# A change to a kernel

A Trainium2 kernel in raw Bass. Each change is traced through the code before it is run; then its result is given, and at the end why.

## The inputs

From the reference program:

~~~python
D_MODEL = 1024
BATCH = 1
SEQ = 512
DEPTH = 1
D_MIX = D_MODEL
CONV_CH = D_MIX // 2
CONV_WIDTH = 31
FOX_HEADS = 8
FOX_HEAD_DIM = 64
FOX_WIDTH = FOX_HEADS * FOX_HEAD_DIM
Q_BLOCK = 128
N_MEM = 256
MEM_HEADS = 4
MEM_HEAD_DIM = 128
MEM_INNER = MEM_HEADS * MEM_HEAD_DIM
D_FF = 4 * D_MODEL
EPS = 1e-6
NEG_INF = -1e30
IN_COLS = 2 * CONV_CH + 3 * FOX_WIDTH + FOX_HEADS
DEPTH_2 = 2
N_MIXERS = 2
N_MLA_LAYERS = (DEPTH_2 + 1) // N_MIXERS
N_HYENA_LAYERS = DEPTH_2 // N_MIXERS
MLA_HEADS = 8
QK_NOPE_DIM = 128
QK_ROPE_DIM = 64
V_HEAD_DIM = 128
Q_LORA_RANK = 384
KV_LORA_RANK = 256
MLA_IN_DIM = Q_LORA_RANK + KV_LORA_RANK + QK_ROPE_DIM
ROPE_THETA = 10000.0
HYENA_ORDER = 2
HYENA_EMB_DIM = 33
HYENA_FILTER_WIDTH = 64
HYENA_FAST_DECAY = 0.3
HYENA_SLOW_DECAY = 1.5
HYENA_TARGET = 1e-2
SHORT_CONV_WIDTH = 3
D_FF_2 = 2816
FFN_CONV_WIDTH = 3
NORM_EPS = 1e-5
RMS_EPS = 1e-6
DEEPNORM_ALPHA = (2.0 * DEPTH_2) ** 0.25
DEEPNORM_BETA = (8.0 * DEPTH_2) ** -0.25
def setup_inputs(seed=0):
    out = dict(first_inputs(seed))
    for name, value in second_inputs(seed + 1).items():
        if name != "x":
            out[name + "_2"] = value
    return out
def setup_inputs(seed=0):
    import zlib
    import numpy as np
    out = dict(_drawn_inputs(seed))
    spreads = {}
    factors = {'mla_g_q_2': 8.0,
     'mla_g_kv_2': 8.0,
     'hy_freq_2': 4.566,
     'hy_d_bias_2': 4.884,
     'ln1_b_2': 2.675}
    for name, (base, spread) in spreads.items():
        noise = np.random.default_rng([zlib.crc32(name.encode()), seed]).standard_normal(out[name].shape)
        drawn = base * np.exp(spread * noise) if base else spread * noise
        out[name] = __import__('jax').numpy.asarray(drawn.astype(out[name].dtype))
    for name, factor in factors.items():
        out[name] = (out[name] * factor).astype(out[name].dtype)
    return out
~~~

## The kernel

This version passes the check below. Parts that the changes do not touch are left out, as marked.

~~~python
from contextlib import ExitStack
import numpy as np
import concourse.bass as bass
from concourse import mybir
F = mybir.dt.float32
R = mybir.dt.float32r
I32 = mybir.dt.int32
ALU = mybir.AluOpType
ACT = mybir.ActivationFunctionType
AX = mybir.AxisListType.X
S = 512
D = 1024
# ... lines 13 to 22 left out
MLA_SCALE = float(192.0 ** -0.5)
# ... lines 24 to 37 left out
CHUNKS = [
    ("dft_cs", 0, 2048), ("dft_kx", 0, 256), *[("win_ag", i, 2048) for i in range(4)], *[("win_v", i, 2048) for i in range(2)],
    *[("win_qk", i, 2048) for i in range(4)], *[("w_mk", i, 2048) for i in range(2)],
    *[("w_out", i, 2048) for i in range(4)],
# ... lines 42 to 51 stand in the diff
for _o in range(2):
    CHUNKS += [("dft_z", 0, 2048), ("dft_i", 0, 2048)]
CHUNKS += [("hy_o", i, 2048) for i in range(4)]
CHUNKS += [("up2_1", i, 2048) for i in range(22)] + [("down2_1", i, 2048) for i in range(11)]
CH = {}
# ... lines 57 to 62 left out
    def then_inc(self, sem, n):
        return self
QUIET = Quiet()
class Values:
# ... lines 67 to 70 left out
    def up(self, sem, *names, by=1):
        n = self.count[id(sem)] = self.count.get(id(sem), 0) + by
        for name in names:
            self.value[name] = (sem, n)
        return sem, by
    def now(self, sem):
        return sem, self.count.get(id(sem), 0)
    def at(self, *name):
        if not self.final:
            return None, 0
        return self.value[name]
class Lane:
    def __init__(self, eng):
        self.eng, self.passed = eng, {}
    def wait_ge(self, sem, value):
        if self.eng is None or self.passed.get(id(sem), 0) >= value:
            return
        self.eng.wait_ge(sem, value)
        self.passed[id(sem)] = value
    def mm(self, out, lhs, rhs, start, stop, shared=False):
        if self.eng is None:
            return QUIET
        if shared:
            return self.eng.matmul(out, lhs, rhs, start=start, stop=stop, skip_group_check=True)
        return self.eng.matmul(out, lhs, rhs, start=start, stop=stop)
    def mm3(self, out, lh, ll, rh, rl, start, stop, shared=False):
        self.mm(out, ll, rh, start, False, shared)
        self.mm(out, lh, rl, False, False, shared)
        return self.mm(out, lh, rh, False, stop, shared)
    def turn(self, out, src, ident):
        return QUIET if self.eng is None else self.eng.transpose(out, src, ident)
    def act(self, out, src, fn, scale=1.0, bias=0.0, total=None):
        if self.eng is None:
            return QUIET
        if total is not None:
            return self.eng.activation(out, src, fn, bias=bias, scale=scale, accum_out=total)
        if fn == ACT.Copy:
            return self.eng.activation(out, src, fn, scale=scale)
        return self.eng.activation(out, src, fn, scale=scale, bias=bias)
    def copy(self, out, src, scale=1.0):
        return self.act(out, src, ACT.Copy, scale)
    def tt(self, out, a, b, op):
        return QUIET if self.eng is None else self.eng.tensor_tensor(out, a, b, op)
    def ts(self, out, a, s1, s2, o1, o2=None):
        if self.eng is None:
            return QUIET
        if s2 is None:
            return self.eng.tensor_scalar(out, a, s1, None, o1)
        return self.eng.tensor_scalar(out, a, s1, s2, o1, o2)
# ... lines 120 to 123 left out
    def low(self, out, src, high):
        return self.tt(out, src, high.bitcast(F), ALU.subtract)
    def recip(self, out, src):
        return QUIET if self.eng is None else self.eng.reciprocal(out, src)
    def rmax(self, out, src):
        return QUIET if self.eng is None else self.eng.reduce_max(out, src, AX)
# ... lines 130 to 137 left out
        self.n, self.order, self.slot, self.before = n, [], {}, {}
    def add(self, *name):
        k = len(self.order)
        self.slot[name] = k % self.n
        self.before[name] = self.order[k - self.n] if k >= self.n else None
        self.order.append(name)
def temporaries():
    ring = Ring(4)
# ... lines 146 to 159 left out
    for n in range(32):
        ring.add("up", n)
    for n in range(8):
        ring.add("y3", n)
    for n in range(5):
# ... lines 165 to 177 stand in the diff
                ring.add("fu", d // 2, n)
        if d == 2:
            for n in range(24):
                ring.add("hy", n)
# ... lines 182 to 194 left out
def build(nc, t):
    es = ExitStack()
    BASE = 16512
    def sb(name, kb, shape, dt=F):
        return nc.alloc_sbuf_tensor_at(name, shape, dt, offset=BASE + int(kb * 1024))
    def sem(name):
        return es.enter_context(nc.semaphore(name))
    with es:
        psum = [es.enter_context(nc.psum_tensor(f"ps{i}", [128, 512], F)) for i in range(8)]
        acc, act_tile, dve_tile, pool_tile = sem("acc"), sem("act_tile"), sem("dve_tile"), sem("pool_tile")
        w_high, w_low, w_low2 = sem("w_high"), sem("w_low"), sem("w_low2")
        w_land = [sem(f"w_land{i}") for i in range(2)]
        kd_stored = [sem(f"kd_stored{i}") for i in range(16)]
        kb_land = [sem("kb_land0"), sem("kb_land1")]
# ... lines 209 to 215 stand in the diff
        V = Values()
        up, at, now = V.up, V.at, V.now
        ring = temporaries()
# ... lines 219 to 223 left out
        PAR = sb("PAR", 72, [128, NPC])
        IDT = sb("IDT", 75, [128, 128])
# ... lines 226 to 231 stand in the diff
        A = 90
        FW = sb("FW", A, [64, 4096])
# ... lines 234 to 287 left out
        Y2 = sb("Y2", A + 32, [128, 8, 512])
        Y3 = sb("Y3", A + 32, [128, 8, 512])
        MID = sb("MID", A + 32, [128, 32, 512])
        MRH = [sb(f"MRH{i}", A + 96 + 2 * i, [128, 512], R) for i in range(5)]
        MRL = [sb(f"MRL{i}", A + 106 + 2 * i, [128, 512], R) for i in range(5)]
        CQF = sb("CQF", A + 60, [128, 6, 512])
        CQH = sb("CQH", A + 32, [128, 3, 512], R)
        CQL = sb("CQL", A + 38, [128, 3, 512], R)
        CVH = sb("CVH", A + 44, [128, 2, 512], R)
        CVL = sb("CVL", A + 48, [128, 2, 512], R)
        KRH = sb("KRH", A + 52, [128, 512], R)
        KRL = sb("KRL", A + 54, [128, 512], R)
        CS = sb("CS", A + 56, [128, 512])
        SN = sb("SN", A + 58, [128, 512])
        POSI = sb("POSI", A + 88, [128, 512], I32)
        ANG = sb("ANG", A + 90, [128, 512])
        AN2 = sb("AN2", A + 92, [128, 512])
# ... lines 305 to 312 stand in the diff
        V2L = sb("V2L", A + 84, [128, 4, 256], R)
        PA = sb("PA", A + 88, [128, 4, 512])
        PAH = sb("PAH", A + 96, [128, 4, 512], R)
        PAL = sb("PAL", A + 104, [128, 4, 512], R)
        QRS = sb("QRS", A + 112, [128, 512])
        PADB = [sb(f"PAD{i}", A + 76 + 2.25 * i, [128, 514]) for i in range(4)]
        VG = [sb(f"VG{i}", A + 32 + 16 * i, [128, 8, 512]) for i in range(3)]
# ... lines 320 to 325 left out
        KB = [sb(f"KB{i}", 8 * i, [128, 2048]) for i in range(2)]
# ... lines 327 to 333 left out
        def bank(*group):
            return psum[bank_of[group]]
        def tmp(*name):
            return TMP[ring.slot[name]]
        def blk(i):
            return slice(128 * i, 128 * i + 128)
# ... lines 340 to 350 left out
        def tensor_program(pe):
            turn, held, tenant, begun = [0], set(), [None] * 8, set()
            def open_bank(*group, hold=False):
                while turn[0] % 8 in held:
                    turn[0] += 1
                i = turn[0] % 8
                turn[0] += 1
                if hold:
                    held.add(i)
                if tenant[i] is not None:
                    pe.wait_ge(*at("free", *tenant[i]))
                tenant[i] = group
                bank_of[group] = i
                return psum[i]
# ... lines 365 to 379 left out
            def column_sum(parts, nb=4):
                for group, ap, need, freed, done in parts:
                    ps = bank(*group) if group in begun else open_bank(*group, hold=True)
                    pe.wait_ge(*at(*need))
# ... lines 384 to 387 left out
                    if freed and done:
                        ins.then_inc(*up(acc, ("tf", *freed), done))
                    elif freed:
                        ins.then_inc(*up(acc, ("tf", *freed)))
                    elif done:
                        ins.then_inc(*up(acc, done))
                    if done:
                        close(*group)
            def spread(*group, slot, nb=4):
                ps = open_bank(*group)
                pe.wait_ge(*at("col", *group))
                for b in range(nb):
                    ins = pe.mm(ps[:, blk(b)], SM[:, slot + b:slot + b + 1].to_broadcast([128, 128]), IDT[:],
                                b == 0, b == nb - 1, shared=True)
                ins.then_inc(*up(acc, group))
            def total(*group, ap, need):
# ... lines 404 to 410 stand in the diff
                    return pe.mm3(ps[:], wh[:, col:col + 128], wl[:, col:col + 128], *operand(k), k == 0, k == KT - 1)
                for c, n in enumerate(chunks):
                    wh, wl = chunk(n)
                    if c == 0 and head:
                        ps = [open_bank(group, base + m, hold=True) for m in range(MT)]
                        for k in range(KT):
                            for m in range(MT):
                                ins = step(ps[m], m, k, wh, wl)
                                if k == KT - 1:
                                    ins.then_inc(*up(acc, (group, base + m), *[("w_used", n)] * (m == MT - 1)))
# ... lines 421 to 423 left out
                            if between and k < KT - 1:
                                between(k)
                    else:
                        for m in range(MT):
                            g = base + c * MT + m
# ... lines 429 to 434 stand in the diff
            def feat(k):
                return HH[:, k, :], HL[:, k, :]
            for l in range(3):
                ps = open_bank("mlp", l)
# ... lines 439 to 445 left out
                pe.mm(ps[0:64, :], lhs, rhs, True, True).then_inc(*up(acc, ("mlp", l)))
            def make_h(sgn, o, c, rb):
                for q in (rb, 2 + rb):
# ... lines 449 to 452 left out
                    pe.mm3(ps[:], H3H[:, blk(q)], H3L[:, blk(q)], WPH[:, w:w + 512], WPL[:, w:w + 512],
                           True, True).then_inc(*up(acc, ("h", sgn, o, q, c)))
            def spectrum(n, o, kind, part, nm, between=None):
                wh, wl = chunk(n)
                for c in range(2):
                    for m in range(nm):
                        ps = open_bank("sp", o, kind, m, c)
                        for kt in range(2):
                            col = kt * 128 * nm + 128 * m + 1024 * part
# ... lines 462 to 511 left out
            for c, n in enumerate(CH["win_v"]):
                wh, wl = chunk(n)
# ... lines 514 to 522 left out
            def qk_tile(n):
                if n >= 8:
                    return
                wh, wl = chunk(CH["win_qk"][n // 2])
# ... lines 527 to 612 left out
            for c, n in enumerate(CH["w_mv"]):
                wh, wl = chunk(n)
# ... lines 615 to 623 left out
            def mem_q(n):
                w = CH["w_mq"][n // 2]
                wh, wl = chunk(w)
                ps = open_bank("mq", n)
                for k in range(8):
                    col = (2 * k + n % 2) * 128
# ... lines 630 to 673 left out
            def down(group, chunks, after):
                ps = [open_bank(group, m) for m in range(8)]
                def step(m, k, kk, wh, wl):
                    col = kk * 1024 + 128 * m
# ... lines 678 to 680 left out
                for c, n in enumerate(chunks[:-1]):
                    wh, wl = chunk(n)
                    for kk in range(2):
# ... lines 684 to 686 left out
                        ins.then_inc(*up(acc, (group, "used", k), *[("w_used", n)] * kk))
                wh, wl = chunk(chunks[-1])
                for m in range(8):
                    for kk in range(2):
                        ins = step(m, 2 * len(chunks) - 2 + kk, kk, wh, wl)
                    ins.then_inc(*up(acc, (group, m), *[("w_used", chunks[-1])] * (m == 7)))
                    if after:
# ... lines 694 to 721 stand in the diff
                    ps = open_bank("kn", p, m)
                    for k in range(2):
                        col = k * 512 + m * 128
                        pe.wait_ge(*at("cvn", k))
                        ins = pe.mm3(ps[:], wh[:, col:col + 128], wl[:, col:col + 128], CVH[:, k, :], CVL[:, k, :],
                                     k == 0, k == 1)
                    ins.then_inc(*up(acc, ("kn", p, m)))
            def mla_v(p):
# ... lines 730 to 753 stand in the diff
                    for i in range(4):
                        pe.wait_ge(*at("lp", h, i))
                        ins = pe.turn(ps[:, blk(i)], PA[:, i, blk(j)], IDT[:])
                    ins.then_inc(*up(acc, ("lt", h, j)))
            def mla_pv(h):
# ... lines 759 to 769 stand in the diff
            for p in range(4):
                mla_t(2 * p)
                mla_s(2 * p + 1)
                mla_pv(2 * p)
# ... lines 774 to 779 stand in the diff
                mla_pv(2 * p + 1)
# ... lines 781 to 812 left out
            for o in range(2):
                n = CH["dft_z"][o]
                wh, wl = chunk(n)
                for m in range(4):
                    for part in range(2):
                        odd = 2 * (part ^ (m // 2))
                        for c in range(2):
                            ps = open_bank("zf", o, m, part, c)
                            for kt in range(2):
                                col = kt * 1024 + 256 * m + 128 * part
# ... lines 823 to 829 left out
                wh, wl = chunk(n)
                def istep(m, k):
                    part, mf = k % 2, k // 2
                    h = part ^ (mf // 2)
                    col = 256 * (4 * part + mf)
# ... lines 835 to 854 left out
        def scalar_program(act):
            done = [0]
            def weights(n):
                while done[0] <= min(n, len(CHUNKS) - 1):
                    i = done[0]
                    done[0] += 1
                    cols, s = CHUNKS[i][2], i % 2
                    act.wait_ge(*at("w_land", i))
                    if i >= 2:
                        act.wait_ge(*at("w_used", i - 2))
                    act.copy(WH[s][:, 0:cols], W32[s][:, 0:cols]).then_inc(*up(w_high, ("w_high", i)))
            def out(*names):
                return up(act_tile, *names)
            def high(dst, src, name, scale=1.0):
                act.copy(dst, src, scale).then_inc(*out((*name, "hi")))
# ... lines 870 to 952 left out
            def root(sums, slot, eps, nb=4):
                act.wait_ge(*at(*sums))
                act.act(SM[:, slot:slot + nb], bank(*sums)[:, 0:nb], ACT.Sqrt, 1.0, par(eps)).then_inc(
                    *out(("root", *sums), ("free", *sums)))
# ... lines 957 to 1122 left out
            def mem_exp(h):
                for i in range(4):
                    need = [("mt", h - 1, 1)] if h else []
# ... lines 1126 to 1180 left out
            act.act(SN[:], ANG[:], ACT.Sin).then_inc(*out(("sine",)))
            act.act(AN2[:], ANG[:], ACT.Abs).then_inc(*out())
            act.wait_ge(*now(act_tile))
            act.act(CS[:], AN2[:], ACT.Sin, -1.0, par("halfpi")).then_inc(*out(("cosine",)))
            roots_next()
            def q_high(n):
                act.wait_ge(*at("nqt", n))
# ... lines 1188 to 1246 stand in the diff
                    if h:
                        act.wait_ge(*at("lo", h - 1))
                    high(PAH[:, j, :], bank("lt", h, j)[:], ("lpt", h, j))
# ... lines 1250 to 1257 stand in the diff
                mla_turned(2 * p)
# ... lines 1259 to 1266 stand in the diff
                mla_out(2 * p + 1)
                if p < 3:
                    mla_v(p + 1)
            def deep(d, n):
                for k in {3: (0,), 4: (1, 2), 5: (3, 4), 6: (5, 6), 7: (7,)}.get(n, ()):
                    act.wait_ge(*at("cx", d, k))
                    act.wait_ge(*at("tf", *ring.before["dc", d, k]))
                    act.act(tmp("dc", d, k)[:], X[:, k, :], ACT.Square, ROOT_D).then_inc(*out(("dcq", d, k)))
            def deep_norm(d, ahead, split=True):
                g, b = (("ln1_g0", "ln1_b0"), ("ln2_g0", "ln2_b0"), ("ln1_g1", "ln1_b1"), ("ln2_g1", "ln2_b1"))[d]
                act.wait_ge(*at("var", d))
                act.act(SM[:, 24:28], SM[:, 24:28], ACT.Sqrt, 1.0, par("eps5")).then_inc(*out(("sd", d)))
                for k in range(8):
# ... lines 1280 to 1282 left out
                    act.act(X[:, k, :], X[:, k, :], ACT.Identity, par(g, k), par(b, k)).then_inc(
# ... lines 1284 to 1365 left out
        def vector_program(dve):
            taps = [0]
            def out(*names):
                return up(dve_tile, *names)
            def weights(n):
                cols, s = CHUNKS[n][2], n % 2
                h = cols // 2
                dve.wait_ge(*at("w_high", n))
                dve.low(WL[s][:, h:cols], W32[s][:, h:cols], WH[s][:, h:cols]).then_inc(*up(w_low2, ("w_low2", n)))
            def low(dst, src, hi, name, *names):
                dve.wait_ge(*at(*name, "hi"))
                dve.low(dst, src, hi).then_inc(*out(name, *names))
            def vacant(*name):
                if ring.before[name] is not None:
                    dve.wait_ge(*at("tf", *ring.before[name]))
# ... lines 1381 to 1546 left out
            def maximum(group, nk, scale, slot):
                i = group[2]
                mx = SM[:, slot + i:slot + i + 1]
                dve.wait_ge(*at(*group))
                dve.rmax(mx, bank(*group)[:, 0:nk]).then_inc(*out())
                dve.wait_ge(*now(dve_tile))
                dve.ts(mx, mx, scale, -1.0, ALU.mult, ALU.mult).then_inc(*out(("max", *group)))
                dve.wait_ge(*at("exp", *group))
                dve.recip(SM[:, slot + 8 + i:slot + 9 + i], SM[:, slot + 4 + i:slot + 5 + i]).then_inc(
                    *out(("rcp", *group)))
# ... lines 1557 to 1651 left out
            def mem_soft(h):
                slot = 32 * (h % 2) + 160
# ... lines 1654 to 1679 left out
            for n in range(32):
# ... lines 1681 to 1685 left out
                dve.wait_ge(*now(dve_tile))
# ... lines 1687 to 1693 left out
            dve.wait_ge(*at("pos"))
            dve.cast(ANG[:], POSI[:]).then_inc(*out())
            dve.wait_ge(*now(dve_tile))
            dve.ts(ANG[:], ANG[:], par("inv"), None, ALU.mult).then_inc(*out())
            reduce_angle(ANG[:], 128, ("angle",))
            dve.wait_ge(*at("sine"))
            dve.ts(SN[:], SN[:], par("sgn"), None, ALU.mult).then_inc(*out(("tab",)))
            def normed(name, group, k, src, g, hi, lo, ready, last):
                dve.wait_ge(*at(group))
                vacant(name, k)
# ... lines 1704 to 1773 stand in the diff
            def deep(d, group, n):
# ... lines 1775 to 1782 left out
            def deep_norm(d, split=True):
                mu, va, sq = SM[:, 12:16], SM[:, 24:28], SM[:, 28:32]
                dve.wait_ge(*at("ds", d))
                dve.ts(mu, bank("ds", d)[:, 0:4], 1.0 / D, None, ALU.mult).then_inc(*out(("col", "mu", d), ("free", "ds", d)))
                dve.wait_ge(*now(dve_tile))
                dve.tt(sq, mu, mu, ALU.mult).then_inc(*out())
                dve.wait_ge(*now(dve_tile))
# ... lines 1790 to 1792 left out
                dve.recip(SM[:, 20:24], va).then_inc(*out(("col", "rstd", d)))
                for k in range(9):
                    if k < 8:
# ... lines 1796 to 1798 left out
                        dve.wait_ge(*now(dve_tile))
# ... lines 1800 to 1857 left out
            for o in range(2):
                for m in range(4):
                    for c in range(2):
                        kr = KB[m % 2][:, half(c)]
# ... lines 1862 to 1918 left out
            def weights(n):
                while done[0] <= min(n, len(CHUNKS) - 1):
                    i = done[0]
                    done[0] += 1
                    cols, s = CHUNKS[i][2] // (2 if i in SHARED else 1), i % 2
                    pool.wait_ge(*at("w_high", i))
                    step = 512 if i in PIECES else cols
                    for q in range(0, cols, step):
                        p = slice(q, q + step)
                        ins = pool.low(WL[s][:, p], W32[s][:, p], WH[s][:, p])
                    ins.then_inc(*up(w_low, ("w_low", i)))
            def out(*names):
                return up(pool_tile, *names)
# ... lines 1932 to 2096 left out
        def sync_program(sp):
            def load(name, dst, src):
                sp.dma(dst, src).then_inc(*up(land[name], (name,), by=16))
            def weights(*chunks):
                for n in chunks:
                    name, i, cols = CHUNKS[n]
                    if n >= 2:
                        sp.wait_ge(*at("w_high", n - 2))
                        sp.wait_ge(*at("w_low", n - 2))
                        if n - 2 in SHARED:
                            sp.wait_ge(*at("w_low2", n - 2))
                    sp.dma(W32[n % 2][:, 0:cols], t[name][i]).then_inc(*up(w_land[n % 2], ("w_land", n), by=16))
# ... lines 2109 to 2156 left out
            for q, (dst, src, row) in enumerate([(QA, CHI, 0), (QA, CLO, 1), (KA, NHI, 2), (KA, NLO, 3)]):
                for g in range(2):
                    sp.dma(dst[row:row + 97:32, g, :].bitcast(F), src[4 * g:4 * g + 4, :].bitcast(F)).then_inc(
                        *up(land[f"aug{q}{g}"], ("aug", q, g), by=16))
# ... lines 2161 to 2174 stand in the diff
                if o:
                    sp.wait_ge(*at("kbu", 0, 0))
# ... lines 2177 to 2183 stand in the diff
                    elif o:
                        sp.wait_ge(*at("kbu", 0, m + 2))
                    else:
                        sp.wait_ge(*at("xs"))
                    for k in range(36):
                        sp.wait_ge(*at("kd", k))
# ... lines 2190 to 2200 stand in the diff
            for k in range(8):
                sp.wait_ge(*at(f"out{k}"))
# ... lines 2203 to 2222 left out
def layout(v):
    f32 = np.float32
    o = {}
    def cut(w, kt, mt):
        K, M = w.shape
        n = M // (128 * mt)
        return np.ascontiguousarray(w.reshape(kt, 128, n, mt * 128).transpose(2, 1, 0, 3).reshape(n, 128, -1))
# ... lines 2230 to 2243 left out
    o["w_mq"] = cut(v["w_mq"][0], 8, 2)
    o["w_mo"] = cut(v["w_mo"][0], 4, 4)
    o["w_up"] = cut(v["w_up"][0], 8, 2)
# ... lines 2247 to 2261 stand in the diff
    o["mla_o"] = cut(v["mla_w_o_2"][0], 8, 2)
    o["hy_in"] = cut(v["hy_w_in_2"][0], 8, 2)
    o["hy_o"] = cut(v["hy_w_o_2"][0], 8, 2)
    for l in range(2):
        up = v["ffn_w_up_2"][l]
# ... lines 2267 to 2298 left out
    fs = np.zeros((64, 256), f32)
# ... lines 2300 to 2305 left out
    def feat(x):
        return np.ascontiguousarray(x.T.reshape(8, 128, -1).transpose(1, 0, 2))
    o["xt"] = feat(v["x"][0])
    o["memt"] = feat(v["mem"][0])
# ... lines 2310 to 2316 stand in the diff
        p[:, POFF[name]:POFF[name] + c.shape[1]] = c
    for n, k in (("g_mix_pre", "norm_mix_pre"), ("g_mix_post", "norm_mix_post"), ("g_mem_pre", "norm_mem_pre"),
# ... lines 2319 to 2354 left out
~~~

## The check

Each version is built for the chip and then run in the instruction-level simulator with its race detector on. The run must end, and the outputs must be finite and agree with the reference within bounds. A version can fail by a data race, a semaphore race, a deadlock, NaN or inf, wrong values, a read of memory that it has not written, or a refusal by the build. The simulator fills memory that was never written with NaN and refuses most reads of bytes that still belong to an earlier tile. The race detector takes semaphore waits and drains, with what follows from them, as order. Queue order serves between TensorE's matmuls and transposes, except in the row-tile case below; on another engine it does not order a compute instruction's write after an earlier compute instruction's read, whatever the distance. It also counts as data races, when nothing orders them, two engines on one PSUM bank and 32-partition quadrant, reads included; two matmuls from different row tiles of one tiling mode into one bank and quadrant; and two Pool instructions in which different Q7 cores both read or both write the same 16 partitions, the cores being counted from each operand's start partition. A wait on an engine's compute instruction covers its earlier compute instructions. Most reads of SBUF or PSUM bytes last written under another tensor's name are refused, padding included.

## Change 1, to the kernel above

~~~diff
--- before.py
+++ after.py
@@ -42,10 +42,10 @@
     *[("w_mv", i, 2048) for i in range(2)],
     *[("w_mq", i, 2048) for i in range(2)], *[("w_mo", i, 2048) for i in range(2)],
     *[("w_up", i, 2048) for i in range(16)], *[("w_down", i, 2048) for i in range(16)],
-    *[("mla_in", i, 2048) for i in range(3)], ("mla_inx", 0, 1024),
+    *[("mla_in", i, 2048) for i in range(3)],
 ]
 for _p in range(4):
-    CHUNKS += [("uq", _p, 1536), ("ukv", _p, 1024)]
+    CHUNKS += [("uq", _p, 1152), ("ukv", _p, 1024)]
 CHUNKS += [("mla_o", i, 2048) for i in range(4)]
 CHUNKS += [("up2_0", i, 2048) for i in range(22)] + [("down2_0", i, 2048) for i in range(11)]
 CHUNKS += [("hy_in", i, 2048) for i in range(12)]
@@ -165,13 +165,10 @@
         ring.add("cq", n)
     for k in range(3):
         ring.add("nq", k)
-    ring.add("rk", 0)
-    ring.add("rk", 1)
     for k in range(2):
         ring.add("nv", k)
     for p in range(4):
-        ring.add("rq", p, 0)
-        ring.add("rq", p, 1)
+        ring.add("rq", p)
     for d in range(4):
         if d in (1, 3):
             for n in range(44):
@@ -209,7 +206,7 @@
         kx_land = sem("kx_land")
         land = {}
         for name in ("par", "idt", "mk", "zf", "f1", "fw", "dec", "wf", "e0", "e000", "e001", "e010", "e011",
-                     "tri", "mem", "pos", "xs", "xl",
+                     "tri", "mem", "pos", "swap", "xs", "xl",
                      *[f"x{k}" for k in range(8)], *[f"aug{q}{g}" for q in range(4) for g in range(2)],
                      *[f"out{k}" for k in range(8)]):
             land[name] = sem("c_" + name)
@@ -226,6 +223,7 @@
         ONE = sb("ONE", 75.5, [128, 128])
         IDR = sb("IDR", 76, [128, 128], R)
         MKR = sb("MKR", 76.5, [128, 128], R)
+        SWAP = sb("SWAP", 76.5, [128, 128])
         SM = sb("SM", 77, [128, 256])
         TMP = [sb(f"TMP{i}", 78 + 2 * i, [128, 512]) for i in range(6)]
         RS, DG = TMP[4], TMP[5]
@@ -305,8 +303,7 @@
         KRS = sb("KRS", A + 94, [128, 512])
         QNH = sb("QNH", A + 60, [128, 2, 512], R)
         QNL = sb("QNL", A + 64, [128, 2, 512], R)
-        QRH = sb("QRH", A + 68, [128, 512], R)
-        QRL = sb("QRL", A + 70, [128, 512], R)
+        QR = [sb(f"QR{i}", A + 68 + 2 * i, [128, 512], R) for i in range(2)]
         KNH = sb("KNH", A + 72, [128, 2, 512], R)
         KNL = sb("KNL", A + 76, [128, 2, 512], R)
         V2H = sb("V2H", A + 80, [128, 4, 256], R)
@@ -404,7 +401,7 @@
                 ps = open_bank(*group)
                 pe.wait_ge(*at(*need))
                 pe.mm(ps[:], ONE[:], ap, True, True).then_inc(*up(acc, group))
-            def gemm(group, chunks, KT, MT, operand, need, after=None, between=None, base=0, head=True):
+            def gemm(group, chunks, KT, MT, operand, need, after=None, between=None, base=0, head=True, within=None):
                 def step(ps, m, k, wh, wl):
                     col = (k * MT + m) * 128
                     pe.wait_ge(*at(*need(k)))
@@ -429,6 +426,8 @@
                             ps = open_bank(group, g)
                             for k in range(KT):
                                 ins = step(ps, m, k, wh, wl)
+                                if within and k == KT // 2:
+                                    within(g)
                             ins.then_inc(*up(acc, (group, g), *[("w_used", n)] * (m == MT - 1)))
                             if after:
                                 after(g)
@@ -694,28 +693,32 @@
                         after(m)
             down("dn", CH["w_down"], None)
             post(3, "y3")
-            def after_in(n):
+            def swap(*group, src, need):
+                ps = open_bank(*group)
+                pe.wait_ge(*at("swap"))
+                pe.wait_ge(*at(*need))
+                pe.mm(ps[:], SWAP[:], src, True, True).then_inc(*up(acc, group))
+            def within_in(n):
                 if n == 4:
                     column_sum([(("cqs",), DG, ("cqadd", 1), None, None),
                                 (("cqs",), tmp("cq", 2), ("cqsq", 2), ("cq", 2), ("cqs",))])
                 if n == 5:
                     spread("nq", slot=12)
-            gemm("mi", CH["mla_in"], 8, 2, feat, lambda k: ("hn", 3, k), after_in)
+            gemm("mi", CH["mla_in"], 8, 2, feat, lambda k: ("hn", 3, k), within=within_in)
+            swap("kx", src=KRS[:], need=("krs",))
             column_sum([(("cvs",), tmp("cq", n), ("cqsq", n), ("cq", n), ("cvs",) if n == 4 else None)
                         for n in (3, 4)])
-            gemm("mx", CH["mla_inx"], 8, 1, feat, lambda k: ("hn", 3, k))
-            spread("nv", slot=20)
             def mla_uq(p):
                 n = CH["uq"][p]
                 wh, wl = chunk(n)
-                for m in range(4):
+                for m in range(3):
                     ps = open_bank("uq", p, m)
                     for k in range(3):
-                        col = (k * 4 + m) * 128
+                        col = (k * 3 + m) * 128
                         pe.wait_ge(*at("cqn", k))
                         ins = pe.mm3(ps[:], wh[:, col:col + 128], wl[:, col:col + 128], CQH[:, k, :], CQL[:, k, :],
                                      k == 0, k == 2)
-                    ins.then_inc(*up(acc, ("uq", p, m), *[("w_used", n)] * (m == 3)))
+                    ins.then_inc(*up(acc, ("uq", p, m), *[("w_used", n)] * (m == 2)))
             def mla_k(p):
                 wh, wl = chunk(CH["ukv"][p])
                 for m in range(2):
@@ -730,24 +733,26 @@
                 n = CH["ukv"][p]
                 wh, wl = chunk(n)
                 for b in range(4):
-                    ps = open_bank("v2", p, b)
+                    c = 256 * (b % 2)
+                    if c == 0:
+                        ps = open_bank("v2", p, b // 2)
                     for k in range(2):
                         col = k * 512 + 256
-                        ins = pe.mm3(ps[:, 0:256], CVH[:, k, blk(b)], CVL[:, k, blk(b)], wh[:, col:col + 256],
+                        ins = pe.mm3(ps[:, c:c + 256], CVH[:, k, blk(b)], CVL[:, k, blk(b)], wh[:, col:col + 256],
                                      wl[:, col:col + 256], k == 0, k == 1)
-                    ins.then_inc(*up(acc, ("v2", p, b), *[("w_used", n)] * (b == 3)))
+                    if c:
+                        ins.then_inc(*up(acc, ("v2", p, b // 2), *[("w_used", n)] * (b == 3)))
             def mla_s(h):
                 p, hh = h // 2, h % 2
-                hd = slice(64 * hh, 64 * hh + 64)
                 for i in range(4):
                     ps = open_bank("ls", h, i)
                     pe.wait_ge(*at("qn", p, hh))
                     pe.wait_ge(*at("kn_", p, hh))
                     pe.mm3(ps[:], QNH[:, hh, blk(i)], QNL[:, hh, blk(i)], KNH[:, hh, :], KNL[:, hh, :], True, False)
-                    pe.wait_ge(*at("qr", p))
+                    pe.wait_ge(*at("qr", p, hh))
                     pe.wait_ge(*at("kr"))
-                    pe.mm3(ps[:], QRH[hd, blk(i)], QRL[hd, blk(i)], KRH[hd, :], KRL[hd, :],
-                           False, True).then_inc(*up(acc, ("ls", h, i)))
+                    pe.mm(ps[:], QR[hh][:, blk(i)], KRL[:], False, False)
+                    pe.mm(ps[:], QR[hh][:, blk(i)], KRH[:], False, True).then_inc(*up(acc, ("ls", h, i)))
             def mla_t(h):
                 for j in range(4):
                     ps = open_bank("lt", h, j)
@@ -759,11 +764,15 @@
                 ps = open_bank("lo", h)
                 for j in range(4):
                     pe.wait_ge(*at("lpt", h, j))
-                    pe.wait_ge(*at("vl", h // 2, j))
+                    pe.wait_ge(*at("vl", h // 2, j // 2))
                     ins = pe.mm3(ps[:], V2H[:, j, blk(h % 2)], V2L[:, j, blk(h % 2)], PAH[:, j, :], PAL[:, j, :],
                                  j == 0, j == 3)
                 ins.then_inc(*up(acc, ("lo", h)))
+            def swap_q(p):
+                swap("qx", p, src=QRS[:], need=("qrs", p))
             mla_uq(0)
+            spread("nv", slot=20)
+            swap_q(0)
             mla_k(0)
             mla_s(0)
             mla_v(0)
@@ -774,6 +783,7 @@
                 if p < 3:
                     mla_uq(p + 1)
                     mla_k(p + 1)
+                    swap_q(p + 1)
                 mla_t(2 * p + 1)
                 if p < 3:
                     mla_s(2 * p + 2)
@@ -1188,59 +1198,70 @@
                 high(CQH[:, n, :], tmp("nq", n)[:], ("cqn", n))
             for c, n in enumerate(CH["mla_in"]):
                 weights(n + 1)
-                for i in (2 * c, 2 * c + 1):
-                    if i == 5:
-                        root(("cqs",), 8, "eps6")
-                    act.wait_ge(*at("mi", i))
-                    if i < 5:
+                for m in (2 * c, 2 * c + 1):
+                    i = m - 1
+                    act.wait_ge(*at("mi", m))
+                    if m:
                         for k in range(8):
                             act.wait_ge(*at("xr", 3, k))
-                        act.copy(CQF[:, i, :], bank("mi", i)[:]).then_inc(*out(("cqf", i)))
+                        act.copy(CQF[:, i, :], bank("mi", m)[:]).then_inc(*out(("cqf", i)))
                         act.wait_ge(*at("tf", *ring.before["cq", i]))
-                        act.act(tmp("cq", i)[:], bank("mi", i)[:], ACT.Square, (384.0 if i < 3 else 256.0) ** -0.5).then_inc(
-                            *out(("cqsq", i), ("free", "mi", i)))
+                        act.act(tmp("cq", i)[:], bank("mi", m)[:], ACT.Square, (384.0 if i < 3 else 256.0) ** -0.5).then_inc(
+                            *out(("cqsq", i), ("free", "mi", m)))
                     else:
                         act.wait_ge(*at("angle"))
-                        act.copy(KRS[:], bank("mi", 5)[:]).then_inc(*out(("krs",), ("free", "mi", 5)))
-                        for k in range(3):
-                            q_high(k)
+                        act.copy(KRS[:], bank("mi", 0)[:]).then_inc(*out(("krs",)))
+                    if m == 4:
+                        root(("cqs",), 8, "eps6")
+            for k in range(3):
+                q_high(k)
             root(("cvs",), 16, "eps6")
-            weights(CH["mla_inx"][0] + 1)
+            weights(CH["uq"][0] + 1)
             act.wait_ge(*at("rkt"))
-            high(KRH[:], tmp("rk", 0)[:], ("kr",))
-            for k in range(2):
-                act.wait_ge(*at("nvt", k))
-                high(CVH[:, k, :], tmp("nv", k)[:], ("cvn", k))
-            def mla_uq(p):
+            high(KRH[:], AN2[:], ("kr",))
+            def query(p):
+                act.wait_ge(*at("uq", p, 2))
+                if p:
+                    act.wait_ge(*at("qx", p - 1))
+                act.copy(QRS[:], bank("uq", p, 2)[:]).then_inc(*out(("qrs", p)))
+            def nope(p):
                 weights(CH["uq"][p] + 1)
                 for m in range(2):
                     act.wait_ge(*at("uq", p, m))
                     if p:
                         act.wait_ge(*at("ls", 2 * p - 1, 3))
                     else:
-                        act.wait_ge(*at("nvt", 1))
+                        act.wait_ge(*at("nqt", 2))
                     high(QNH[:, m, :], bank("uq", p, m)[:], ("qn", p, m))
-                act.wait_ge(*at("uq", p, 2))
-                if p:
-                    act.wait_ge(*at("rqt", p - 1))
-                act.copy(QRS[:], bank("uq", p, 2)[:]).then_inc(*out(("qrs", p), ("free", "uq", p, 2)))
+            def rotated(p):
                 act.wait_ge(*at("rqt", p))
-                high(QRH[:], tmp("rq", p, 0)[:], ("qr", p))
+                for m in range(2):
+                    hd = slice(64 * m, 64 * m + 64)
+                    high(QR[m][hd, :], tmp("rq", p)[hd, :], ("qr", p, m))
+            nope(0)
+            query(0)
+            for k in range(2):
+                act.wait_ge(*at("nvt", k))
+                high(CVH[:, k, :], tmp("nv", k)[:], ("cvn", k))
             def mla_k(p):
                 weights(CH["ukv"][p] + 1)
                 for m in range(2):
                     act.wait_ge(*at("kn", p, m))
                     high(KNH[:, m, :], bank("kn", p, m)[:], ("kn_", p, m))
             def mla_v(p):
-                for b in range(4):
+                for b in range(2):
                     act.wait_ge(*at("v2", p, b))
                     if p:
                         act.wait_ge(*at("lo", 2 * p - 1))
-                    high(V2H[:, b, :], bank("v2", p, b)[:, 0:256], ("vl", p, b))
+                    high(V2H[:, 2 * b:2 * b + 2, :], bank("v2", p, b)[:].rearrange("p (a c) -> p a c", a=2), ("vl", p, b))
             def mla_exp(h):
                 for i in range(4):
                     need = [("lt", h - 1, 3)] if h else [("kr",), ("krs",)]
                     expo(("ls", h, i), PA[:, i, :], 512, MLA_SCALE, 32 * (h % 2) + 160, *need)
+                for i in range(4):
+                    s = 32 * (h % 2) + 168 + i
+                    act.wait_ge(*at("rcp", "ls", h))
+                    act.act(PA[:, i, :], PA[:, i, :], ACT.Identity, SM[:, s:s + 1]).then_inc(*out(("lp", h, i)))
             def mla_turned(h):
                 for j in range(4):
                     act.wait_ge(*at("lt", h, j))
@@ -1250,8 +1271,8 @@
             def mla_out(h):
                 act.wait_ge(*at("lo", h))
                 high(HH[:, h, :], bank("lo", h)[:], ("lom", h))
-            mla_uq(0)
             mla_k(0)
+            rotated(0)
             mla_exp(0)
             mla_v(0)
             for p in range(4):
@@ -1259,8 +1280,10 @@
                 mla_exp(2 * p + 1)
                 mla_out(2 * p)
                 if p < 3:
-                    mla_uq(p + 1)
+                    nope(p + 1)
+                    query(p + 1)
                     mla_k(p + 1)
+                    rotated(p + 1)
                 mla_turned(2 * p + 1)
                 if p < 3:
                     mla_exp(2 * p + 2)
@@ -1704,70 +1727,85 @@
                 dve.stt(tmp(name, k)[:], src, par(g, k), bank(group)[:], ALU.mult, ALU.mult).then_inc(
                     *out((name + "t", k), *[("free", group)] * last))
                 low(lo, tmp(name, k)[:], hi, (ready, k), ("tf", name, k))
+            dve.wait_ge(*at("cosine"))
+            dve.wait_ge(*at("krs"))
+            dve.tt(AN2[:], bank("mi", 0)[:], CS[:], ALU.mult).then_inc(*out(("free", "mi", 0)))
             inverse(("cqs",), 8, [("col", "nq")])
             for k in range(3):
                 dve.wait_ge(*at("cqf", k))
                 normed("nq", "nq", k, CQF[:, k, :], "g_q", CQH[:, k, :], CQL[:, k, :], "cqn", k == 2)
+            def rope(plain, copied, swapped, dst, name):
+                x = bank(*swapped)[:]
+                if plain:
+                    dve.wait_ge(*at(*copied))
+                    dve.tt(dst, bank(*plain)[:], CS[:], ALU.mult).then_inc(*out(("free", *plain)))
+                dve.wait_ge(*at(*swapped))
+                dve.tt(x, x, SN[:], ALU.mult).then_inc(*out())
+                dve.wait_ge(*now(dve_tile))
+                dve.tt(dst, dst, x, ALU.add).then_inc(*out(name, ("free", *swapped)))
+            rope(None, None, ("kx",), AN2[:], ("rkt",))
+            low(KRL[:], AN2[:], KRH[:], ("kr",))
             inverse(("cvs",), 16, [("col", "nv")])
-            def rope(a, b, t1, t2, freed, name, *names):
-                dve.tt(t1, a, CS[:], ALU.mult).then_inc(*out())
-                dve.tt(t2, b, SN[:], ALU.mult).then_inc(*out(freed))
-                dve.wait_ge(*now(dve_tile))
-                dve.tt(t1, t1, t2, ALU.add).then_inc(*out(name, *names))
-            dve.wait_ge(*at("cosine"))
-            dve.wait_ge(*at("tab"))
-            dve.wait_ge(*at("krs"))
-            dve.wait_ge(*at("mx", 0))
-            vacant("rk", 0)
-            vacant("rk", 1)
-            rope(KRS[:], bank("mx", 0)[:], tmp("rk", 0)[:], tmp("rk", 1)[:], ("free", "mx", 0), ("rkt",),
-                 ("tf", "rk", 1))
-            low(KRL[:], tmp("rk", 0)[:], KRH[:], ("kr",), ("tf", "rk", 0))
+            def nope(p):
+                for m in range(2):
+                    low(QNL[:, m, :], bank("uq", p, m)[:], QNH[:, m, :], ("qn", p, m), ("free", "uq", p, m))
+            nope(0)
             for k in range(2):
                 dve.wait_ge(*at("cqf", 3 + k))
                 normed("nv", "nv", k, CQF[:, 3 + k, :], "g_kv", CVH[:, k, :], CVL[:, k, :], "cvn", k == 1)
-            def mla_uq(p):
+            def turn_q(p):
+                vacant("rq", p)
+                if p:
+                    dve.wait_ge(*at("ls", 2 * p - 1, 3))
+                rope(("uq", p, 2), ("qrs", p), ("qx", p), tmp("rq", p)[:], ("rqt", p))
+            def rotated(p):
                 for m in range(2):
-                    low(QNL[:, m, :], bank("uq", p, m)[:], QNH[:, m, :], ("qn", p, m), ("free", "uq", p, m))
-                dve.wait_ge(*at("qrs", p))
-                dve.wait_ge(*at("uq", p, 3))
-                vacant("rq", p, 0)
-                vacant("rq", p, 1)
-                rope(QRS[:], bank("uq", p, 3)[:], tmp("rq", p, 0)[:], tmp("rq", p, 1)[:], ("free", "uq", p, 3),
-                     ("rqt", p), ("tf", "rq", p, 1))
-                low(QRL[:], tmp("rq", p, 0)[:], QRH[:], ("qr", p), ("tf", "rq", p, 0))
+                    hd, other = slice(64 * m, 64 * m + 64), slice(64 - 64 * m, 128 - 64 * m)
+                    low(QR[m][other, :], tmp("rq", p)[hd, :], QR[m][hd, :], ("qr", p, m), *[("tf", "rq", p)] * m)
             def mla_k(p):
                 for m in range(2):
                     low(KNL[:, m, :], bank("kn", p, m)[:], KNH[:, m, :], ("kn_", p, m), ("free", "kn", p, m))
             def mla_v(p):
-                for b in range(4):
-                    low(V2L[:, b, :], bank("v2", p, b)[:, 0:256], V2H[:, b, :], ("vl", p, b), ("free", "v2", p, b))
-            def mla_soft(h):
+                for b in range(2):
+                    low(V2L[:, 2 * b:2 * b + 2, :], bank("v2", p, b)[:].rearrange("p (a c) -> p a c", a=2),
+                        V2H[:, 2 * b:2 * b + 2, :], ("vl", p, b), ("free", "v2", p, b))
+            def mla_max(h):
                 slot = 32 * (h % 2) + 160
                 for i in range(4):
-                    maximum(("ls", h, i), 512, MLA_SCALE, slot)
+                    mx = SM[:, slot + i:slot + i + 1]
+                    dve.wait_ge(*at("ls", h, i))
+                    dve.rmax(mx, bank("ls", h, i)[:]).then_inc(*out())
                     dve.wait_ge(*now(dve_tile))
-                    dve.ts(PA[:, i, :], PA[:, i, :], SM[:, slot + 8 + i:slot + 9 + i], None, ALU.mult).then_inc(
-                        *out(("lp", h, i)))
+                    dve.ts(mx, mx, MLA_SCALE, -1.0, ALU.mult, ALU.mult).then_inc(*out(("max", "ls", h, i)))
+            def mla_rcp(h):
+                slot = 32 * (h % 2) + 164
+                dve.wait_ge(*at("exp", "ls", h, 3))
+                dve.recip(SM[:, slot + 4:slot + 8], SM[:, slot:slot + 4]).then_inc(*out(("rcp", "ls", h)))
             def mla_turned(h):
                 for j in range(4):
                     low(PAL[:, j, :], bank("lt", h, j)[:], PAH[:, j, :], ("lpt", h, j), ("free", "lt", h, j))
             def mla_out(h):
                 low(HL[:, h, :], bank("lo", h)[:], HH[:, h, :], ("lom", h), ("free", "lo", h))
-            mla_uq(0)
+            turn_q(0)
             mla_k(0)
-            mla_soft(0)
+            rotated(0)
+            mla_max(0)
+            mla_rcp(0)
             mla_v(0)
             for p in range(4):
                 mla_turned(2 * p)
-                mla_soft(2 * p + 1)
+                mla_max(2 * p + 1)
+                mla_rcp(2 * p + 1)
                 mla_out(2 * p)
                 if p < 3:
-                    mla_uq(p + 1)
+                    nope(p + 1)
                     mla_k(p + 1)
+                    turn_q(p + 1)
+                    rotated(p + 1)
                 mla_turned(2 * p + 1)
                 if p < 3:
-                    mla_soft(2 * p + 2)
+                    mla_max(2 * p + 2)
+                    mla_rcp(2 * p + 2)
                 mla_out(2 * p + 1)
                 if p < 3:
                     mla_v(p + 1)
@@ -2161,14 +2199,17 @@
             weights(*range(7, 15))
             sp.wait_ge(*at("qk", 7))
             load("mem", MX[:], t["memt"])
-            weights(*range(15, 60))
+            weights(*range(15, 59))
+            sp.wait_ge(*at("fs", 7, 3))
+            load("swap", SWAP[:], t["consts"][:, 768:896])
+            weights(59)
             sp.wait_ge(*at("rps", 3))
             load("pos", POSI[:], t["pos"])
-            weights(*range(60, 109))
+            weights(*range(60, 108))
             for k in range(8):
                 sp.wait_ge(*at("x1", 1, k))
             load("xs", XD, X[:])
-            weights(*range(109, 120))
+            weights(*range(108, 119))
             for o in range(2):
                 for i in (22, 23):
                     sp.wait_ge(*at("hyu", i))
@@ -2177,7 +2218,7 @@
                 for k in (8, 9, 26, 27)[2 * o:2 * o + 2]:
                     sp.wait_ge(*at("kd", k))
                 sp.dma(KX[:], KD[o, 8]).then_inc(*up(kx_land, ("kx", o), by=16))
-                weights(120 + 2 * o)
+                weights(119 + 2 * o)
                 for m in range(4):
                     if m >= 2:
                         sp.wait_ge(*at("kbu", o, m - 2))
@@ -2190,11 +2231,11 @@
                     sp.dma(KB[m % 2][:].rearrange("p (a c) -> p a c", a=2),
                            KD[o, 2 * m:2 * m + 2].rearrange("a p c -> p a c")).then_inc(
                         *up(kb_land[m % 2], ("kb", o, m), by=16))
-                weights(121 + 2 * o)
+                weights(120 + 2 * o)
             sp.wait_ge(*at("kbu", 1, 2))
             sp.wait_ge(*at("kbu", 1, 3))
             load("xl", X[:], XD)
-            weights(*range(124, len(CHUNKS)))
+            weights(*range(123, len(CHUNKS)))
             for k in range(8):
                 sp.wait_ge(*at("x1", 3, k))
                 load(f"out{k}", t["out"][:, k, :], X[:, k, :])
@@ -2247,15 +2288,12 @@
     o["w_down"] = rows(v["w_down"][0], 2)
     mi = v["mla_w_in_2"][0]
     kr = mi[:, 640:704]
-    sw = np.concatenate([kr[:, 32:64], kr[:, 0:32]], 1)
-    o["mla_in"] = cut(np.concatenate([mi[:, 0:640], kr, kr], 1), 8, 2)
-    o["mla_inx"] = cut(np.concatenate([sw, sw], 1), 8, 1)
+    o["mla_in"] = cut(np.concatenate([kr, kr, mi[:, 0:640]], 1), 8, 2)
     uq = v["mla_w_uq_2"][0].reshape(384, 8, 192)
     qn, q1, q2 = uq[:, :, 0:128], uq[:, :, 128:160], uq[:, :, 160:192]
     qr = np.concatenate([q1, q2], 2)
-    qs = np.concatenate([q2, q1], 2)
-    uqp = np.concatenate([qn.reshape(384, 4, 256), qr.reshape(384, 4, 128), qs.reshape(384, 4, 128)], 2)
-    o["uq"] = cut(uqp.reshape(384, 2048), 3, 4)
+    uqp = np.concatenate([qn.reshape(384, 4, 256), qr.reshape(384, 4, 128)], 2)
+    o["uq"] = cut(uqp.reshape(384, 1536), 3, 3)
     ukv = v["mla_w_ukv_2"][0].reshape(256, 4, 2, 256)
     ukp = np.concatenate([ukv[..., 0:128].reshape(256, 4, 256), ukv[..., 128:256].reshape(256, 4, 256)], 2)
     o["ukv"] = cut(ukp.reshape(256, 2048), 2, 4)
@@ -2310,7 +2348,7 @@
     o["pos"] = np.ascontiguousarray(np.broadcast_to(v["positions_2"], (128, 512)))
     i_, j_ = np.arange(128)[:, None], np.arange(128)[None]
     o["consts"] = np.concatenate([np.eye(128), np.where(j_ <= i_, 0.0, -1e30), (i_ <= j_) * 1.0,
-                                  np.ones((128, 384))], 1).astype(f32)
+                                  np.ones((128, 384)), np.eye(128)[np.arange(128) ^ 32]], 1).astype(f32)
     p = np.zeros((128, NPC), f32)
     def put(name, x):
         c = x.reshape(-1, 128).T
~~~

### Trace

1. The hunks, in order.
- CHUNKS: `mla_inx` goes, so every chunk after it moves down one; `uq` shrinks to 1152 columns.
- Ring: `rk` goes; one `rq` per p instead of two.
- New semaphore `swap`; new tensor SWAP at 76.5, on MKR's bytes. QRH/QRL become QR[0], QR[1] at A+68 and A+70.
- TensorE: `within` hook, `swap` matmuls, `uq` with 3 tiles, `v2` two blocks per bank, scores over QR with KRL and KRH.
- ScalarE: mi 0 is now the rotary key; order `nope`, `query`, `rotated`; probabilities scaled here.
- VectorE: `rope` in place, `nope(0)` placed before the `nv` normalisation, `mla_max`/`mla_rcp`.
- Sync: indices shifted, `swap` load. Layout: reordered weights, swap matrix.

2. Chunk indices. mla_in is 56 to 58. uq0 was 60 and is now 59; dft_z 0 was 117 and is now 116. The late sync calls change from 109, 120+2o, 121+2o, 124 to 108, 119+2o, 120+2o, 123, all minus one. Is `weights(59)` before `pos` a cycle? It waits on `w_high` 57, the same number as in the old `range(15, 60)`, and chunk 57 is the same chunk. Closed. Hard-coded indices in the pool program are left out of the print.

3. SWAP. 128 fp32 are 512 bytes, 76.5 to 77, just below SM at 77. The DMA waits on `("fs", 7, 3)`, whose name marks the last fox score; the MKR reads stand in lines left out. TensorE waits on `swap` before reading. The slice 768:896 of consts follows 128+128+128+384 = 768 columns, and index xor 32 exchanges the 32-row halves in each 64. Values are right.

4. Scores. QR[0] holds head 0's high part on partitions 0-63 and its low part on 64-127; QR[1] is mirrored. KRH and KRL hold the key twice, since the weights are `kr, kr`. QR times KRL plus QR times KRH gives all four products. In the `low` in VectorE's `rotated`, both inputs start at 64m and the output at the other half, which suits the quadrant advice for two SBUF inputs.

5. v2 packing. Block b=1 starts with start=True in the bank that holds block 0. The Trainium skill's PSUM page says that this clears has_written bits, not data. Block 0 is already complete, so nothing later accumulates onto it. Closed.

6. Key rotation. ScalarE copies mi 0 into KRS after `angle`. VectorE waits on `cosine`, which follows ScalarE's last read of AN2, then on `krs`, and writes AN2. `rope` waits on `kx`, multiplies the bank by SN, waits on `now(dve_tile)` and adds. PA at A+88 covers AN2 and KRS; `mla_exp(0)` needs `kr`, which follows `rkt` and so `kx`. The TensorE read of KRS is covered too.

7. The `within` calls. At g=4, k=4 TensorE sums `cqsq` 2, from mi 3, already issued. ScalarE takes the root after mi 4, which needs TensorE to finish that tile. At g=5 the `nq` spread needs VectorE's `inverse`, which needs that root. No cycle.

8. The CQF region, since `nope(0)` moved. CQF is at A+60 with 2 KiB per index: index 0 at 60, 1 at 62, 2 at 64, 3 at 66, 4 at 68. QNH is at A+60: m=0 at 60, m=1 at 62. QNL is at A+64: m=0 at 64, m=1 at 66. QR[0] is at 68.
ScalarE's writes of QNH now wait on `("nqt", 2)` instead of `("nvt", 1)`. CQF 0 and 1 are consumed by then, so QNH is safe. CQF 2 is consumed too, so QNL m=0 is safe.

9. What of QNL m=1, on CQF 3? VectorE runs `nope(0)`, thus `low(QNL[:, 1, :], bank("uq", 0, 1)[:], QNH[:, 1, :], ...)`, a write of A+66 to A+68. Only after that comes `normed("nv", "nv", k, CQF[:, 3 + k, :], ...)`; with k=0 it reads CQF[:, 3, :], the same 2 KiB. CQF 3 is the first half of the kv latent, written by ScalarE for m=4, i=3. Its only normalising read has not happened. The old `nvt` wait protected exactly this, and the old VectorE order ran `nv` before `mla_uq(0)`. The latent is destroyed on every schedule.

10. Is anything between that write and the read an order? The waits before the k=0 `stt` are `cqf 3`, `nv` and `vacant("nv", 0)`. `cqf 3` is an old ScalarE tick. `nv` comes from TensorE's spread, which waits on `col nv` from `inverse`, before `nope(0)`. With a four-slot ring, `vacant` waits for `cq` 4, freed by the `cvs` column sum, also earlier. None follows the tick of QNL m=1, and no `now(dve_tile)` stands there. The Trainium skill's VectorE page says that the per-op DRAIN does not make a same-engine read-after-write safe. So the read and the write just in front of it are unordered: a data race. The same read also meets bytes last written under QNL's name, which the check refuses as well.

11. The remaining places. QR[0] over CQF 4: ScalarE writes it after `rqt`, issued by VectorE's `turn_q(0)` after both `nv` steps; safe. KRH is read from AN2 after `rkt`; safe. `mla_rcp` waits on the last exp and ScalarE waits on `rcp` before scaling PA; that wait covers its own earlier exps through VectorE. `rq` reuse waits on the `tf` given with m=1.

12. Weighing. The collision of QNL[:, 1, :] with the live CQF[:, 3, :] is certain. It can be named in two ways at one instruction: an unordered VectorE write and read, or a read of another tensor's bytes. The missing wait makes the race the likelier first report; the stale-name refusal is a close second. Even without either, the values would be wrong. The forecast is a data race at the first `nv` normalisation.

Verdict before the run: it fails with a data race (chance of passing: 3 in 100).

### Result

The version read memory that it had not written, or went out of bounds.

~~~text
RuntimeError: Attempt to read data for sbuf tensor CQF_144 (id: 101) accessed memory that's potentially conflicting with
  - QNL_158 (line 196, 
~~~

## Trying a fix

Step 9 found this fault: the message's CQF_144 (id 101) is the latent tile and QNL_158 its conflicting tenant; the 196 stands with QNL, where the text is cut. The refusal came rather than step 10's race. VectorE must run `nope(0)` after both `nv` normalisations.

~~~diff
--- before.py
+++ after.py
@@ -1750,5 +1750,4 @@
                 for m in range(2):
                     low(QNL[:, m, :], bank("uq", p, m)[:], QNH[:, m, :], ("qn", p, m), ("free", "uq", p, m))
-            nope(0)
             for k in range(2):
                 dve.wait_ge(*at("cqf", 3 + k))
@@ -1787,4 +1786,5 @@
             def mla_out(h):
                 low(HL[:, h, :], bank("lo", h)[:], HH[:, h, :], ("lom", h), ("free", "lo", h))
+            nope(0)
             turn_q(0)
             mla_k(0)
~~~

Both latent reads now precede the write of `QNL`. The last `normed` waits for ScalarE's `cvn` high part, which follows `nvt` 1, so the write is ordered too. The new risk is a later release of `uq` banks 0 and 1, but the `nv` spread and `swap_q(0)` need neither, so no cycle appears. Left-out Pool lines with fixed chunk indices, and code after this point that has not run yet, remain the main danger. Chance of passing: 75 in 100.

The patched version passed the check.

The pass bears the cause out: the k=0 `nv` read of CQF 3 now comes before the m=1 write of QNL. The patch cures the fault, though it was not run on a chip. "VectorE must run `nope(0)` after both `nv` normalisations" is too strong: with `CQF` and `QNL` left on these bytes, only the m=1 `low` has to follow the k=0 read. Splitting the helper there would also serve (not run). The patch gives up the early placement of `nope(0)` on VectorE.

## Why change 1 failed

The deciding rule is the check's: most reads of bytes last written under another tensor's name are refused, and this one was. Before the change, the `nvt` wait ahead of QNH, on which the QNL write depends, and VectorE's order of `nv` before `mla_uq(0)` protected these lines. A chip would be harmed: from the code, half of the kv latent is overwritten before its normalising read (not run).

The trace in hindsight. Steps 8 and 9 found the real cause. The error is in the ranking by step 12, and so in the verdict: it called "the missing wait" the likelier first report, with the stale-name refusal second, and assumed without checking that the race report comes first.

The missing wait was a side issue. Adding one between `nope(0)` and the `normed` call would order the pair and still leave CQF 3 holding QNL's data, so the ownership fault stands on every schedule. The message confirms that this refusal came first; it says nothing on whether a race would also be reported (not run).

In the patched version the bytes still overlap, but the read comes first.

To carry over. When a change moves a write ahead of a read, work out the byte range of each index of overlapping tensors and look for a live one; if live data is overwritten whatever the waits, a wait does not cure it, so reckon with the refused read and not only with the race.
